# A change to a kernel

A Trainium2 kernel in raw Bass. Each change is traced through the code before it is run; then its result is given, and at the end why.

## The inputs

From the reference program:

~~~python
D_MODEL = 1024
BATCH = 1
SEQ = 256
DEPTH = 1
CHUNK = 64
D_SSM = D_MODEL // 2
SSM_GROUP = 16
N_GROUPS = D_SSM // SSM_GROUP
STATE = 64
N_HEADS = 8
HEAD_DIM = 64
D_ATTN = N_HEADS * HEAD_DIM
D_IN = D_SSM + 3 * D_ATTN
D_FF = 4 * D_MODEL
Q_BLOCK = 128
EPS = 1e-6
DT_MIN = 1e-3
DT_MAX = 1e-1
DEPTH_2 = 2
MLA_HEADS = 8
MLA_NOPE = 64
MLA_ROPE = 32
MLA_V = 64
MLA_Q_RANK = 256
MLA_KV_RANK = 128
NSA_HEADS = 8
NSA_KV_HEADS = 2
NSA_HPG = NSA_HEADS // NSA_KV_HEADS
NSA_HD = 64
NSA_ROT = NSA_HD // 4
L_CMP = 32
S_CMP = 16
CMP_HIDDEN = 128
L_SLC = 64
N_SEL = 16
WINDOW = 512
ROPE_THETA = 500000.0
D_FF_2 = 2816
ALPHA = (2 * DEPTH_2) ** 0.25
BETA = (8 * DEPTH_2) ** -0.25
LN_EPS = 1e-5
RMS_EPS = 1e-6
NEG = -1e30
BIG = 1e30
SPLITS = (MLA_Q_RANK, MLA_KV_RANK, MLA_ROPE, NSA_HEADS * NSA_HD, 6 * NSA_KV_HEADS * NSA_HD, 3 * NSA_HEADS, D_MODEL, D_MODEL)
D_IN_2 = sum(SPLITS)
_drawn_inputs = setup_inputs
def setup_inputs(seed=0):
    out = dict(first_inputs(seed))
    for name, value in second_inputs(seed + 1).items():
        if name != "x":
            out[name + "_2"] = value
    return out
def setup_inputs(seed=0):
    import zlib
    import numpy as np
    out = dict(_drawn_inputs(seed))
    spreads = {}
    factors = {'norm_mix': 5.144,
     'A_re': 64.0,
     'A_im': 3.159,
     'log_dt': 3.368,
     'B_re': 4.492,
     'B_im': 4.495,
     'C_re': 4.512,
     'C_im': 4.514,
     'b_glu': 8.0,
     'b_gate': 8.0,
     'norm_mlp': 3.25,
     'norm_final': 2.691,
     'q_norm_g_2': 8.0,
     'kv_norm_g_2': 8.0,
     'cmp_pe_k_2': 8.0,
     'cmp_k_w1_2': 3.432,
     'cmp_k_b1_2': 37.444,
     'cmp_k_w2_2': 3.366,
     'cmp_pe_v_2': 6.732,
     'cmp_v_b1_2': 8.0}
    for name, (base, spread) in spreads.items():
        noise = np.random.default_rng([zlib.crc32(name.encode()), seed]).standard_normal(out[name].shape)
        drawn = base * np.exp(spread * noise) if base else spread * noise
        out[name] = __import__('jax').numpy.asarray(drawn.astype(out[name].dtype))
    for name, factor in factors.items():
        out[name] = (out[name] * factor).astype(out[name].dtype)
    return out
~~~

## The kernel

This version passes the check below. Parts that the changes do not touch are left out, as marked.

~~~python
from contextlib import ExitStack
import numpy as np
import concourse.bass as bass
from concourse import mybir
F32 = mybir.dt.float32
F32R = mybir.dt.float32r
BF16 = mybir.dt.bfloat16
ALU = mybir.AluOpType
ACT = mybir.ActivationFunctionType
AX = mybir.AxisListType
P = 128
T = 256
NTT = T // P
D = 1024
KD = D // P
DS = 512
KS = DS // P
HEADS = 8
# ... lines 19 to 33 left out
Q_RANK, KV_RANK, ROPE_M = 256, 128, 32
# ... lines 35 to 63 left out
SLABS1 = FF1 // (2 * P)
# ... lines 65 to 87 left out
def plan():
    slabs, used, last = [], [0, 0, 0], [1, 2]
    def oldest():
        return 3 - sum(last)
    def add(what, part, slot=None):
        if slot is None:
            slot = oldest()
        slabs.append((what, part, slot, used[slot]))
        used[slot] += 1
# ... lines 97 to 99 left out
    def mark(name):
        where[name] = len(slabs)
# ... lines 102 to 120 left out
    for i in range(1, SLABS1):
        add("ff1", i, s)
        add("ff2", i - 1, d)
    add("ff2", SLABS1 - 1)
# ... lines 125 to 160 left out
    return slabs, where
def hybrid_ssm_attention_kernel(nc, a, out):
    slabs, where = plan()
    for n, (_, _, slot, _u) in enumerate(slabs):
        assert n == 0 or slabs[n - 1][2] != slot
# ... lines 166 to 168 left out
    for what, part, slot, _u in slabs:
        total[slot] += num_loads(what, part)
        loads_so_far.append(total[slot])
    with ExitStack() as ctx:
# ... lines 173 to 176 left out
        banks = ctx.enter_context(nc.psum_tensor("bank", [P, 8, 512], F32))
        bank = [banks[:, i, :] for i in range(8)]
# ... lines 179 to 186 left out
        bh = sb("bh", [P, KD, T], F32R)
        bl = sb("bl", [P, KD, T], F32R)
# ... lines 189 to 193 left out
        hid = sb("hid", [P, 2, T])
# ... lines 195 to 208 left out
        earlier = sb("earlier", [P, P], BF16)
# ... lines 210 to 226 left out
        used = [sem(f"used{i}") for i in range(3)]
        dve_chain, act_chain, pool_chain = sem("dve_chain"), sem("act_chain"), sem("pool_chain")
        dve_n, act_n, pool_n = [0], [0], [0]
# ... lines 230 to 256 left out
        gate_half, gate_sum = sem("gate_half"), sem("gate_sum")
        up_half_out, up_sum = sem("up_half_out"), sem("up_sum")
        hid_ready = sem("hid_ready")
        tile_done, tile_half = sem("tile_done"), sem("tile_half")
        hid_step = sem("hid_step")
# ... lines 262 to 265 left out
        def chain(eng, count, s, ins):
            count[0] += 1
            ins.then_inc(s, 1)
            eng.wait_ge(s, count[0])
# ... lines 270 to 275 left out
        def slab_loads(what, part, slot):
# ... lines 277 to 299 left out
            if what == "in2":
# ... lines 301 to 303 left out
                if i == 1:
                    n1, n2 = KV_RANK + ROPE_M, 3 * HEADS
                    v = slab_view(raw, slot, KD, n1 + n2)
                    return [(v[:, :, 0:n1], cols(w, C_KV, n1)), (v[:, :, n1:], cols(w, C_GN, n2))]
# ... lines 308 to 335 left out
        def sp_slab(sp, n, part=None, more=0):
            what, p0, slot, u = slabs[n]
            part = p0 if part is None else part
            if not (isinstance(more, int) and u + more == 0):
                sp.wait_ge(split[slot], more + u)
            for dst, src in slab_loads(what, part, slot):
                sp.dma_start(dst, src).then_inc(raw_full[slot], 16)
        def slab_pieces(buf, n, halves):
            what, part, slot, _u = slabs[n]
# ... lines 345 to 350 left out
        def act_round(act, n, more=0):
            what, part, slot, u = slabs[n]
            act.wait_ge(raw_full[slot], more * 16 + 16 * loads_so_far[n])
            if not (isinstance(more, int) and u + more == 0):
                act.wait_ge(used[slot], more + u)
            for src, dst in zip(slab_pieces(raw, n, False), slab_pieces(wh, n, True)):
                ins = act.copy(dst, src)
            ins.then_inc(rounded[slot], 1)
        def dve_split(dve, n, more=0):
            what, part, slot, u = slabs[n]
            dve.wait_ge(rounded[slot], more + u + 1)
            for src, upper, dst in zip(slab_pieces(raw, n, False), slab_pieces(wh, n, True), slab_pieces(wl, n, True)):
                ins = dve.tensor_tensor(dst, src, upper.bitcast(F32), ALU.subtract)
            ins.then_inc(split[slot], 1)
        def act_round_half(act, n, j):
            _w, _p, slot, u = slabs[n]
            if j == 0:
                act.wait_ge(raw_full[slot], 16 * loads_so_far[n])
                act.wait_ge(used[slot], u)
            c = slice(j * SLAB // 2, (j + 1) * SLAB // 2)
            ins = act.copy(wh[:, slot, c], raw[:, slot, c])
            if j == 1:
                ins.then_inc(rounded[slot], 1)
        def dve_split_quarter(dve, n, j):
            _w, _p, slot, u = slabs[n]
            if j == 0:
                dve.wait_ge(rounded[slot], u + 1)
            words = slab_words(_w, _p)
            c = slice(j * words // 4, (j + 1) * words // 4)
            ins = dve.tensor_tensor(wl[:, slot, c], raw[:, slot, c], wh[:, slot, c].bitcast(F32), ALU.subtract)
            if j == 3:
                ins.then_inc(split[slot], 1)
        def pe_slab(pe, n, more=0):
            slot, u = slabs[n][2:]
            pe.wait_ge(split[slot], more + u + 1)
            return slot
        def mm3(pe, o, wa, wb, xa, xb, start, stop, swap=False):
            for n, (w, x) in enumerate(((wa, xa), (wa, xb), (wb, xa))):
                if swap:
                    w, x = x, w
                mm = pe.matmul(o, w, x, start=start and n == 0, stop=stop and n == 2, skip_group_check=True)
            return mm
        zeros_t = zero_w[:, :].rearrange("p (a c) -> p a c", a=1).to_broadcast([P, T // P, P])
        def zero_bank(pe, b):
            for c in range(2):
                mm = pe.matmul(bank[b][:, c * T:(c + 1) * T], zero_w[:, :], zeros_t, start=c == 0, stop=True,
                               skip_group_check=True)
            return mm
        def rows_part(pe, slot, b0, xh, xl, k0, tt, half):
            t = slice(tt * P, (tt + 1) * P)
            for k in range(2):
                mm = mm3(pe, two(bank[b0 + 2 * tt + half]), xh[:, k0 + k, t], xl[:, k0 + k, t],
                         feats(slab_view(wh, slot, 2, D)[:, k, :], half), feats(slab_view(wl, slot, 2, D)[:, k, :], half), False, False)
            return mm
        def rows_pe(pe, slot, b0, xh, xl, k0, j):
            for tt in range(NTT):
                pe.wait_ge(seeded, 2 * (j - 1) + tt + 1)
                for half in range(2):
                    mm = rows_part(pe, slot, b0, xh, xl, k0, tt, half)
            mm.then_inc(used[slot], 1)
        def rows_two(pe, b0, j, wait_a, wait_b):
            slot_a, *a = wait_a()
            for half in range(2):
                rows_part(pe, slot_a, b0, *a, 0, half)
            slot_b, *b = wait_b()
            for half in range(2):
                rows_part(pe, slot_b, b0, *b, 0, half).then_inc(tok_half, 1)
            for half in range(2):
                mm = rows_part(pe, slot_a, b0, *a, 1, half)
            mm.then_inc(used[slot_a], 1)
            rows_part(pe, slot_b, b0, *b, 1, 0).then_inc(tok_half, 1)
            if j < J_LAST:
                turn_half(pe, j, 0)
            rows_part(pe, slot_b, b0, *b, 1, 1).then_inc(used[slot_b], 1)
        def ffn_pe(pe, n0, iters, has_up, ih0, j):
            per = 3 if has_up else 2
            net = net_index(j)
            def up_half(n, more, b, by_tile=False, turn=None):
                slot = pe_slab(pe, n, more)
                def upper(f, k):
                    return pe.matmul(two(bank[b + f]), slab_view(wh, slot, KD, WCOLS)[:, k, f * P:(f + 1) * P],
                                     u_parts[:, k, :, :], start=k == 0, stop=False, skip_group_check=True)
                def lower(f, k):
                    return pe.matmul(bank[b + f][:, 0:T], slab_view(wl, slot, KD, WCOLS)[:, k, f * P:(f + 1) * P], uh[:, k, :],
                                     start=False, stop=k == KD - 1, skip_group_check=True)
                for f in range(2):
                    for k in range(KD):
                        upper(f, k)
                    for k in range(KD):
                        mm = lower(f, k)
                    if by_tile and f == 0:
                        mm.then_inc(tile_done, 1)
                    if turn is not None and f == 0:
                        turn_product(turn)
                mm.then_inc(used[slot], 1)
            def turn_product(b):
                pe.wait_ge(hid_step, 2 * ih0 + 1)
                for f in range(2):
                    for tt in range(NTT):
# ... lines 450 to 459 stand in the diff
                rows_pe(pe, slot, 0, hh, hl, 0, j)
            def last_hidden(n, i, xh, xl):
                slot = pe_slab(pe, n)
                pe.wait_ge(hid_ready, i + ih0 + 1)
                return slot, xh, xl, 0
            if not has_up:
                pe.wait_ge(res_copy_act, 2)
            first_tokens(pe, n0, 4, j - 1)
            n1 = n0 + (2 if has_up else 1)
            if has_up:
                first_tokens(pe, n0 + 1, 6)
                pe.wait_ge(ffn_act, ih0 - SLABS1 + 1)
                gate(n1, turn=7)
            else:
                pe.wait_ge(res_copy_act, 4)
                gate(n1, b=6, turn=5)
            down(n1 + 1, 0)
            if has_up:
                up_half(n1 + 2, 0, 6)
            with pe.Fori(2, iters - 1, 1) as i:
                gate(n1, i - 1, i)
                down(n1 + 1, i - 1, i - 1)
# ... lines 482 to 489 stand in the diff
        def ffn_split(eng, do, n0, iters, has_up, epilogue, opening, then=None):
# ... lines 491 to 498 stand in the diff
            def turn(i, more, at):
                step(at, "gate", i, more)
                step(at + 1, "down", i - 1, more)
                if has_up:
                    step(at + 2, "up", i, more)
            opening()
            with eng.Fori(2, iters - 2, 1) as i:
                turn(i, i - 1, n1)
            turn(iters - 2, 0, n1 + per * (iters - 3))
            last = n1 + per * (iters - 2)
            do(eng, last + 2)
            epilogue("gate", last, iters - 1, 0)
            if last + 3 < len(slabs):
                do(eng, last + 3)
            if then is not None:
                then("gate", iters - 1)
            if has_up:
                epilogue("up", last + 1, iters - 1, 0)
                if last + 4 < len(slabs):
                    do(eng, last + 4)
            epilogue("down", last + per - 1, iters - 2, 0)
            epilogue("down", last + per, iters - 1, 0)
        def net_index(j):
            return 0 if j == 2 else gated_net(j) + 1
        def gated_net(j):
            return 2 * ((j - 3) // 3) + (j - 3) % 3 // 2
        gate_z, up_z = gates[:, 0:2, :], gates[:, 2:4, :]
        def halves(b):
            return [banks[:, b:b + 2, h * T:(h + 1) * T] for h in range(2)]
        def seed(act, j, b0, scale, tt):
            if b0 == 4:
                act.wait_ge(bank_zero, (j - 1) // 3 + 1)
            else:
                act.wait_ge(norm_out, parts_count(j - 1, 1, 1))
            if j == 2:
                act.wait_ge(res_copy_act, 4)
            for half in range(2):
                ins = act.activation(two(bank[b0 + 2 * tt + half]), feats(res_tok[:, tt, :], half), ACT.Copy, scale=scale)
            ins.then_inc(seeded, 1)
        def ffn_act_engine(act, n0, iters, has_up, ih0, j, scale):
            net = net_index(j)
            def epilogue(what, n, i, more):
                if what == "down":
# ... lines 542 to 551 stand in the diff
                    act.copy(up_z, halves(6)[1]).then_inc(up_half_out, 1)
                    return
                if not (isinstance(i, int) and i == 0):
                    act.wait_ge(hid_ready, i + ih0)
                b = 6 if isinstance(i, int) and i == 1 and not has_up else 4
                act.copy(gate_z, halves(b)[1]).then_inc(gate_half, 1)
            def silu(what, i):
                if what == "gate" and has_up:
                    act.wait_ge(gate_sum, i + (ih0 - net))
                    act.activation(act_out[:, :, :], gate_z, ACT.Silu).then_inc(ffn_act, 1)
            def first_step(n, function, s):
                wait_used(act, n)
                act.activation(act_out[:, :, :], two(bank[4]), function).then_inc(s, 1)
            def round_product(b):
                act.wait_ge(hid_turned, net + 1)
                act.copy(hh[:, :, :], two(bank[b])).then_inc(hid_step, 1)
            def opening_gated():
                act_round(act, n0 + 3)
                first_step(n0, ACT.Silu, ffn_act)
                act_round(act, n0 + 2)
                seed(act, j, 0, scale, 0)
                act_round(act, n0 + 4)
                round_product(7)
                epilogue("gate", n0 + 2, 1, 0)
                seed(act, j, 0, scale, 1)
                silu("gate", 1)
                act_round(act, n0 + 5)
                epilogue("up", n0 + 4, 1, 0)
                act_round(act, n0 + 6)
            def opening_plain():
                act_round(act, n0 + 2)
                first_step(n0, ACT.Relu, relu_done)
                for tt in range(NTT):
                    seed(act, j, 0, scale, tt)
                round_product(5)
                epilogue("gate", n0 + 1, 1, 0)
                act_round(act, n0 + 3)
                act_round(act, n0 + 4)
            ffn_split(act, act_round, n0, iters, has_up, epilogue, opening_gated if has_up else opening_plain, then=silu)
# ... lines 591 to 596 stand in the diff
                    dve.tensor_tensor(gate_z, gate_z, halves(b)[0], ALU.add).then_inc(gate_sum, 1)
                    if has_up or not (isinstance(i, int) and i == iters - 1):
                        return
                if has_up and what == "down":
                    return
                if not has_up and what == "down":
                    i = i + 1
                    if isinstance(i, int) and i >= iters - 1:
                        return
# ... lines 606 to 612 stand in the diff
                    dve.tensor_tensor(bl[:, 0, :], hid[:, 0, :], bh[:, 0, :].bitcast(F32), ALU.subtract)
                    dve.wait_ge(up_half_out, i + (ih0 - SLABS1 + 1 - net))
                    dve.tensor_tensor(up_z[:, 1, :], up_z[:, 1, :], bank[7][:, 0:T], ALU.add).then_inc(up_sum, 1)
                    dve.wait_ge(up_sum, i + (ih0 - SLABS1 + 1 - net))
                    dve.tensor_tensor(hid[:, 1, :], act_out[:, 1, :], up_z[:, 1, :], ALU.mult).then_inc(hid_step, 1)
                    dve.wait_ge(hid_step, 2 * i + (2 * ih0 + 1))
                    dve.tensor_copy(bh[:, 1, :], hid[:, 1, :]).then_inc(hid_step, 1)
                    dve.wait_ge(hid_step, 2 * i + (2 * ih0 + 2))
                    dve.tensor_tensor(bl[:, 1, :], hid[:, 1, :], bh[:, 1, :].bitcast(F32), ALU.subtract).then_inc(hid_ready, 1)
                    return
                if has_up:
                    dve.wait_ge(up_half_out, i + (ih0 - SLABS1 + 1 - net))
                    dve.tensor_tensor(up_z, up_z, halves(6)[0], ALU.add).then_inc(up_sum, 1)
                    dve.wait_ge(up_sum, i + (ih0 - SLABS1 + 1 - net))
                    dve.wait_ge(ffn_act, i + (ih0 - SLABS1 + 1))
                    dve.tensor_tensor(hid[:, :, :], act_out[:, :, :], up_z, ALU.mult).then_inc(hid_step, 1)
                else:
                    if what == "down":
                        slot, u = slabs[n][2:]
                        dve.wait_ge(used[slot], more + u + 1)
                    dve.wait_ge(gate_sum, i + (ih0 - net))
                    dve.scalar_tensor_tensor(out=hid[:, :, :], in0=gate_z, scalar=0.0, in1=gate_z,
                                             op0=ALU.max, op1=ALU.mult).then_inc(hid_step, 1)
                dve.wait_ge(hid_step, 2 * i + (2 * ih0 + 1))
                last = isinstance(i, int) and i == iters - 1
                xh, xl = (bh[:, 0:2, :], bl[:, 0:2, :]) if last else (hh[:, :, :], hl[:, :, :])
                dve.tensor_copy(xh, hid[:, :, :]).then_inc(hid_step, 1)
                dve.wait_ge(hid_step, 2 * i + (2 * ih0 + 2))
                dve.tensor_tensor(xl, hid[:, :, :], xh.bitcast(F32), ALU.subtract).then_inc(hid_ready, 1)
            def lower_product(b):
                dve.wait_ge(hid_step, 2 * ih0 + 2)
                dve.tensor_tensor(hl[:, :, :], two(bank[b]), hh[:, :, :].bitcast(F32), ALU.subtract).then_inc(hid_ready, 1)
            def opening_gated():
                dve_split(dve, n0 + 3)
                dve_split(dve, n0 + 2)
                wait_used(dve, n0 + 1)
                dve.wait_ge(ffn_act, ih0 - SLABS1 + 1)
                dve.tensor_tensor(hid[:, :, :], act_out[:, :, :], two(bank[6]), ALU.mult).then_inc(hid_step, 1)
                lower_product(7)
                dve_split(dve, n0 + 4)
                epilogue("gate", n0 + 2, 1, 0)
                dve_split(dve, n0 + 5)
                epilogue("up", n0 + 4, 1, 0)
                dve_split(dve, n0 + 6)
            def opening_plain():
                dve.wait_ge(relu_done, 1)
                dve.tensor_tensor(hid[:, :, :], act_out[:, :, :], act_out[:, :, :], ALU.mult).then_inc(hid_step, 1)
                dve_split(dve, n0 + 2)
                lower_product(5)
                epilogue("gate", n0 + 1, 1, 0)
                dve_split(dve, n0 + 3)
                epilogue("down", n0 + 2, 0, 0)
                dve_split(dve, n0 + 4)
            ffn_split(dve, dve_split, n0, iters, has_up, epilogue, opening_gated if has_up else opening_plain)
        BIG = ["mix1", "mlp1", "final1"] + [(w, l) for l in range(LAYERS) for w in ("fa", "mix", "fb")]
        BIG = {name: j for j, name in enumerate(BIG)}
        res_tok = res[:, :, :].rearrange("p k t -> p (k t)").rearrange("p (a d) -> p a d", a=NTT)
        y_tok = sq[:, :, :].rearrange("p k t -> p (k t)").rearrange("p (a d) -> p a d", a=NTT)
        gain_t, bias_t = (tmp[:, :, :].rearrange("p k t -> p (k t)")[:, i * D:(i + 1) * D] for i in range(2))
        def feats(x, half):
            return x[:, half * 512:(half + 1) * 512].rearrange("p (a c) -> p a c", a=2)
        def z_sums(j, tt, half):
            return bank[Z_BANK[j] + 2 * tt + half]
        def turned_tile(k):
            b = START_BANKS[k // 4]
            return banks[:, b:b + 2, (k % 4) * P:(k % 4 + 1) * P]
        def scaled_tile(k):
            return tmp[:, k % 4, :]
        def by_half(tile):
            return tile.rearrange("p (a t) -> p a t", a=NTT)
        Z_BANK = {j: 4 if j in (1, 4, 7) else 0 for j in range(1, 9)}
        START_BANKS = (6, 2)
        LAST_SLAB = [None, where["out1"] + 3, where["ffn1"] + 2 * SLABS1 - 1]
        for l in range(LAYERS):
            LAST_SLAB += [where[("fa", l)] + 3 * SLABS2 - 1, where[("out2", l)] + 3, where[("fb", l)] + 3 * SLABS2 - 1]
        def out_count(j, tt, half):
            return 4 * (j - 1) + 2 * tt + half + 1
        def parts_count(j, tt, half):
            return KD + out_count(j, tt, half)
        def turn_half(pe, j, tt):
# ... lines 693 to 699 left out
        def big_act(act, j, next_round, eps):
            def round_half(tt):
                c = slice(tt * P, (tt + 1) * P)
                for half in range(2):
                    act.wait_ge(turned, 2 + out_count(j, tt, half))
                    act.copy(uh[:, 4 * half:4 * half + 4, c],
                             bank[2 * tt + half].rearrange("p (k t) -> p k t", k=4)).then_inc(norm_h, 1)
            act.activation(affine[:, 0, 1:2], quarter[:, 1:2], ACT.Sqrt)
            for tt in range(NTT):
# ... lines 709 to 713 left out
                if j == 1:
                    for half in range(2):
                        act.wait_ge(tok_out, out_count(j, tt, half))
                        act.copy(res_tok[:, tt, half * 512:(half + 1) * 512], z_sums(j, tt, half)).then_inc(res_copy_act, 1)
# ... lines 718 to 726 left out
        def big_stats(dve, j, rms, tt):
            link = lambda ins: chain(dve, dve_n, dve_chain, ins)
# ... lines 729 to 735 left out
        def big_out(dve, j, rms, tt):
            link = lambda ins: chain(dve, dve_n, dve_chain, ins)
            if not rms:
                dve.wait_ge(tok_stats, 2 * j + tt + 1)
            for half in range(2):
                c = slice(half * 512, (half + 1) * 512)
                if not rms:
                    link(dve.scalar_tensor_tensor(out=y_tok[:, tt, c], in0=z_sums(j, tt, half), scalar=moments[:, tt, 0:1],
                                                  in1=gain_t[:, c], op0=ALU.subtract, op1=ALU.mult))
# ... lines 745 to 754 left out
        def big_lower(dve, j, tt):
            c = slice(tt * P, (tt + 1) * P)
            for half in range(2):
                k = slice(4 * half, 4 * half + 4)
                dve.wait_ge(norm_h, out_count(j, tt, half))
                dve.tensor_tensor(ul[:, k, c], bank[2 * tt + half].rearrange("p (k t) -> p k t", k=4),
                                  uh[:, k, c].bitcast(F32), ALU.subtract).then_inc(norm_out, 1)
# ... lines 762 to 771 left out
        def start_parts(dve):
            for k in range(KD):
                dve.wait_ge(norm_v, k + 1)
                v = scaled_tile(k)
                chain(dve, dve_n, dve_chain, dve.tensor_copy(uh[:, k, :], v))
                dve.tensor_tensor(ul[:, k, :], v, uh[:, k, :].bitcast(F32), ALU.subtract).then_inc(norm_out, 1)
# ... lines 778 to 802 left out
        def norm_act(act, idx, tb, kt, scale, y, o_h, meanwhile=None):
# ... lines 804 to 807 left out
            for k in range(kt):
                act.wait_ge(scaled, tb + k + 1)
                act.copy(o_h(k), y(k)).then_inc(small_h, 1)
        def norm_dve(dve, idx, tb, kt, gain, y, o_h, o_l):
            dve.wait_ge(root_done, idx + 1)
            chain(dve, dve_n, dve_chain, dve.reciprocal(rstd[:, :], rstd[:, :]))
            for k in range(kt + 2):
# ... lines 815 to 817 left out
                if k >= 2:
                    dve.wait_ge(small_h, tb + k - 1)
                    dve.tensor_tensor(o_l(k - 2), y(k - 2), o_h(k - 2).bitcast(F32), ALU.subtract).then_inc(small_out, 1)
# ... lines 821 to 837 left out
        c_nat = [flat(hid).rearrange("p (i a s) -> p i a s", i=4, a=2), flat(stat).rearrange("p (i a s) -> p i a s", i=4, a=2)]
# ... lines 839 to 864 left out
        def used_by(n):
            return slabs[n][2], slabs[n][3] + 1
        def wait_used(eng, n):
            slot, c = used_by(n)
            eng.wait_ge(used[slot], c)
        def lin_pe(pe, n, b, ready=None, kt=KD, c=WCOLS, tiles=2, xa=tile_u, xb=tile_l, inc=True):
# ... lines 871 to 881 left out
            if inc:
                mm.then_inc(used[slot], 1)
            return mm
        def first_tokens(pe, n, b, j=None):
# ... lines 886 to 896 left out
            mm.then_inc(used[slot], 1)
        def lin_quarter(pe, n, b, j):
            slot = slabs[n][2]
# ... lines 900 to 905 left out
            if j == 3:
                mm.then_inc(used[slot], 1)
        def lin_tokens(pe, n, b, c0, width, c, kt=KD, at=0, xa=uh, xb=ul):
            slot = slabs[n][2]
# ... lines 910 to 937 left out
        def b1_sp(sp):
# ... lines 939 to 959 left out
            with sp.Fori(1, SLABS1, 1) as i:
# ... lines 961 to 964 left out
            sp_slab(sp, n0 + 2 * SLABS1 - 1)
        def pool_consts(pool):
            def link(ins):
                chain(pool, pool_n, pool_chain, ins)
# ... lines 969 to 1003 left out
        def start_vectors(eng, names):
            for name in names:
# ... lines 1006 to 1011 left out
                eng.dma_start(rows_in[r0:r0 + src.shape[0], 0:P], src).then_inc(vec_in, 16)
# ... lines 1013 to 1026 left out
        def b1_dve_start(dve):
            link = lambda ins: chain(dve, dve_n, dve_chain, ins)
# ... lines 1029 to 1050 left out
            dve.tensor_tensor(wl[:, 0, c], raw[:, 0, c], wh[:, 0, c].bitcast(F32), ALU.subtract)
# ... lines 1052 to 1054 left out
        def b1_dve_params(dve):
            link = lambda ins: chain(dve, dve_n, dve_chain, ins)
# ... lines 1057 to 1062 left out
            link(dve.tensor_scalar(col(WHOLE), col(TURNS), ROUND, ROUND, ALU.add, ALU.subtract))
            dve.tensor_tensor(col(FRAC), col(TURNS), col(WHOLE), ALU.subtract).then_inc(prep_dve, 1)
        def b1_dve_factors(dve):
            link = lambda ins: chain(dve, dve_n, dve_chain, ins)
# ... lines 1067 to 1070 left out
            link(dve.tensor_scalar(col(ARE), col(ARE), 1.0, None, ALU.subtract))
# ... lines 1072 to 1082 left out
            TT(col(FIM), col(FIM), col(CT), ALU.subtract)
            TT(col(FIM), col(FIM), col(INV), ALU.mult)
        def b1_dve_inputs(dve):
            link = lambda ins: chain(dve, dve_n, dve_chain, ins)
# ... lines 1087 to 1092 left out
            TT(b_bar[0], b_bar[0], t0, ALU.subtract)
# ... lines 1094 to 1096 left out
        def b1_act_diag(act):
            act.wait_ge(zeroed, len(b_diag + c_t) + 1)
            act.wait_ge(b_bar_in, 1)
            for i in range(2):
                for g in range(2):
                    act.copy(b_diag[i][64 * g:64 * g + 64, :, 16 * g:16 * g + 16],
# ... lines 1103 to 1139 left out
        def dve_phase(dve, i):
            c, s = phase(i, 0), phase(i, 1)
            dve.wait_ge(ph_in, i + 1)
            chain(dve, dve_n, dve_chain, dve.tensor_scalar(c, s, ROUND, ROUND, ALU.add, ALU.subtract))
            dve.tensor_tensor(s, s, c, ALU.subtract).then_inc(ph_ready, 1)
        def act_phase(act, i):
            c, s = phase(i, 0), phase(i, 1)
            act.wait_ge(ph_ready, i + 1)
            chain(act, act_n, act_chain, act.activation(c, s, ACT.Abs))
            chain(act, act_n, act_chain, act.activation(s, s, ACT.Sin, scale=2 * PI))
# ... lines 1150 to 1176 left out
        def dve_state(dve, s):
            i, j = s // 4, s % 4
            link = lambda ins: chain(dve, dve_n, dve_chain, ins)
# ... lines 1180 to 1187 left out
            dve.tensor_tensor(hid[:, :, :], two(bank[s % 2]), sin2, ALU.mult).then_inc(bu_free, 1)
            dve.wait_ge(bu_free, s + 1)
            dve.tensor_tensor(stat[:, 0, :], act_out[:, 0, :], hid[:, 1, :], ALU.add)
            link(dve.tensor_tensor(stat[:, 1, :], act_out[:, 1, :], hid[:, 0, :], ALU.subtract))
# ... lines 1192 to 1240 left out
        def act_softplus(act, h):
            link = lambda ins: chain(act, act_n, act_chain, ins)
# ... lines 1243 to 1255 left out
        def act_o(act, j):
            act.wait_ge(av_done, 2 * j + 2)
            act.copy(bh[:, KS + j, :], bank[6][:, 0:T]).then_inc(o_half, 1)
        def dve_o(dve, j):
            dve.wait_ge(o_half, j + 1)
            dve.tensor_tensor(bl[:, KS + j, :], bank[6][:, 0:T], bh[:, KS + j, :].bitcast(F32), ALU.subtract).then_inc(o_taken, 1)
        def pe_slab1(pe, g, half=None):
            n, b = N_IN1 + g, 4 + g % 2
            slot = slabs[n][2]
# ... lines 1265 to 1279 left out
            if half != 0:
                mm.then_inc(used[slot], 1)
        def b1_pe(pe):
# ... lines 1283 to 1364 left out
            upper = lambda off: ((lambda k: bh[:, off + k, :]), (lambda k: bl[:, off + k, :]))
# ... lines 1366 to 1380 left out
            ffn_pe(pe, N_FFN1, SLABS1, False, 0, 2)
        def pe_up(pe, n0, r, ready_b, ready_a, free_banks):
            for q in range(4):
# ... lines 1384 to 1391 left out
                lin_pe(pe, n0 + q, 2 * (q % 2), None, KS, 512, 4,
                       lambda k, off=off: bh[:, off + k, :], lambda k, off=off: bl[:, off + k, :])
# ... lines 1394 to 1401 left out
        def act_up(act, n0, r, q):
            p = q // 2
            if q % 2:
                for f in range(2):
                    k = 4 * p + 2 * f
                    act.wait_ge(merged_sum, 4 * r + 2 * p + f + 1)
                    act.copy(uh[:, k:k + 2, :], merged[:, k:k + 2, :]).then_inc(merged_h, 1)
# ... lines 1409 to 1415 left out
        def dve_merge(dve, r, p, read):
# ... lines 1417 to 1420 left out
            for f, k in enumerate(two_tiles):
                dve.wait_ge(merged_h, 4 * r + 2 * p + f + 1)
                dve.tensor_tensor(ul[:, k, :], merged[:, k, :], uh[:, k, :].bitcast(F32), ALU.subtract).then_inc(merged_l, 1)
# ... lines 1424 to 1428 left out
        def act_evict(act, g):
            wait_used(act, N_IN1 + g)
            b = bank[4 + g % 2]
            if g < 2:
                act.copy(us[:, 2 * g:2 * g + 2, :], two(b)).then_inc(lin_free[g % 2], 1)
# ... lines 1434 to 1442 left out
        def b1_act(act):
            link = lambda ins: chain(act, act_n, act_chain, ins)
# ... lines 1445 to 1457 left out
            for half in range(2):
                c = slice(half * SLAB // 2, (half + 1) * SLAB // 2)
                act.copy(wh[:, 0, c], raw[:, 0, c]).then_inc((first_half, rounded[0])[half], 1)
# ... lines 1461 to 1538 left out
            for i in range(2):
                link(act.activation(us[:, 2 * i:2 * i + 2, :], us[:, 2 * i:2 * i + 2, :], ACT.Gelu_apprx_tanh))
                act.copy(bh[:, 2 * i:2 * i + 2, :], us[:, 2 * i:2 * i + 2, :]).then_inc(gelu_h, 1)
# ... lines 1542 to 1549 left out
            for i in range(2):
                act.wait_ge(glu_y, i + 1)
                act.copy(bh[:, 2 * i:2 * i + 2, :], us[:, 2 * i:2 * i + 2, :]).then_inc(glu_h, 1)
# ... lines 1553 to 1562 left out
            ffn_act_engine(act, N_FFN1, SLABS1, False, 0, 2, 0.5)
            big_act(act, 2, N_FFN1 + 2 * SLABS1 + 1, 1)
        def b1_dve(dve):
            link = lambda ins: chain(dve, dve_n, dve_chain, ins)
# ... lines 1567 to 1569 left out
            dve.tensor_tensor(wl[:, 0, c], raw[:, 0, c], wh[:, 0, c].bitcast(F32), ALU.subtract).then_inc(split[0], 1)
# ... lines 1571 to 1621 left out
            for i in range(2):
                dve.wait_ge(gelu_h, i + 1)
                dve.tensor_tensor(bl[:, 2 * i:2 * i + 2, :], us[:, 2 * i:2 * i + 2, :], bh[:, 2 * i:2 * i + 2, :].bitcast(F32),
                                  ALU.subtract).then_inc(gelu_l, 1)
# ... lines 1626 to 1634 left out
            for i in range(2):
                dve.wait_ge(glu_h, i + 1)
                dve.tensor_tensor(bl[:, 2 * i:2 * i + 2, :], us[:, 2 * i:2 * i + 2, :], bh[:, 2 * i:2 * i + 2, :].bitcast(F32),
                                  ALU.subtract).then_inc(glu_l, 1)
# ... lines 1639 to 1650 left out
            ffn_dve_engine(dve, N_FFN1, SLABS1, False, 0, 2)
            big_dve(dve, 2, True, N_FFN1 + 2 * SLABS1 + 1)
# ... lines 1653 to 1675 left out
        probs = [flat(hid)[:, 0:ATT], flat(act_out)[:, 0:ATT], late[:, 0:ATT], late[:, ATT:2 * ATT]]
        probs_t = [flat(stat)[:, 0:ATT], small[:, 768:768 + ATT], late[:, 2 * ATT:3 * ATT], late[:, 3 * ATT:4 * ATT]]
        p_cmp_t = small[0:N_CMP, 1344:3392]
        x_f = [flat(act_out)[:, 0:480], flat(hid)[:, 0:480]]
        x_halves = [[flat(t_)[:, 512 * i:512 * i + 480] for t_ in (bh, bl)] for i in range(2)]
# ... lines 1681 to 1783 left out
        def b2_pe(pe, l):
            nj = BIG[("fa", l)]
            ffn_pe(pe, where[("fa", l)], SLABS2, True, SLABS1 + 2 * l * SLABS2, nj)
            n0 = where[("in2", l)]
            first_tokens(pe, n0, 5, nj)
            for i in range(6):
# ... lines 1790 to 1797 left out
                slot = slabs[n][2]
                if i != 1:
                    lin_pe(pe, n, b)
                else:
# ... lines 1802 to 1809 left out
                    mm.then_inc(used[slot], 1)
# ... lines 1811 to 1834 left out
            mm.then_inc(used[slot], 1)
            pe_perm(pe, l, 3)
            pe.wait_ge(small_out, vt + 1)
            def cmp_hidden(i):
# ... lines 1839 to 1845 left out
                mm.then_inc(used[slot], 1)
# ... lines 1847 to 1871 left out
            mm.then_inc(used[slot], 1)
# ... lines 1873 to 1933 left out
            ffn_pe(pe, where[("fb", l)], SLABS2, True, SLABS1 + (2 * l + 1) * SLABS2, nj + 2)
# ... lines 1935 to 1944 left out
        def act_turned(act, l, p, e):
# ... lines 1946 to 1949 left out
            act.copy(probs_t[2 * (p % 2) + e], bank[2 + e][:, 0:ATT]).then_inc(t_taken, 1)
        def group_ends(p):
            return p < HEADS // 2 or (p - HEADS // 2) % 2 == 1
        def act_blocks(act, l, i):
# ... lines 1954 to 1957 left out
            for par in range(2):
                for g in range(KVH):
                    for half in range(2):
                        ins = act.copy(o[64 * par:64 * par + 64, 8 * half:8 * half + 8, g, :],
# ... lines 1962 to 1966 left out
        def b2_act(act, l):
            link = lambda ins: chain(act, act_n, act_chain, ins)
            nj = BIG[("fa", l)]
            ffn_act_engine(act, where[("fa", l)], SLABS2, True, SLABS1 + 2 * l * SLABS2, nj, 2 * ALPHA)
# ... lines 1971 to 1974 left out
            act.copy(vsw, bank[5].rearrange("p (a w d) -> p a w d", a=NTT, w=2)).then_inc(v_read, 1)
            for i in range(6):
# ... lines 1977 to 1985 left out
                if i == 0:
                    act.copy(cq, two(b)).then_inc(norm_in, 2)
                    idx, tb = norms[("q", l)]
                    norm_squares(act, tb, 2, lambda k: cq[:, k, :])
                elif i == 1:
                    act.copy(ckv, b[:, 0:T]).then_inc(norm_in, 1)
                    act.activation(gn_f, b[32:56, T:2 * T], ACT.Tanh, scale=0.5).then_inc(gn_in, 1)
                    act.copy(kpe, b[0:ROPE_M, T:2 * T]).then_inc(lin2[1], 1)
# ... lines 1994 to 2001 left out
                elif i == 4:
                    act.copy(rope_raw[r % 2][:, 0, :], b[:, 0:T])
                    act.copy(vc, b[:, T:2 * T]).then_inc(lin2[0], 2)
                else:
                    act.copy(rope_raw[r % 2], two(b)).then_inc(lin2[1], 1)
# ... lines 2007 to 2014 left out
            for i in range(2):
# ... lines 2016 to 2018 left out
                act.copy(ctok[i], bank[6 + i][0:2 * N_CMP, 0:P]).then_inc(ctok_in, 1)
            act_round(act, where[("ukv", l)] + 2)
            act.wait_ge(tok_done, l + 1)
            for tt in range(NTT):
                act.copy(vm[:, tt, :], bank[4 + tt][:, :]).then_inc(lin2[tt], 1)
# ... lines 2024 to 2028 left out
            for b in range(4):
                act.copy(km[0:HD, 2 * b:2 * b + 2, :], two(bank[b])[0:HD]).then_inc(km_k, 1)
# ... lines 2031 to 2035 left out
            for s in range(NP + 2):
# ... lines 2037 to 2046 left out
                if s >= 2 and group_ends(s - 2):
                    act.wait_ge(o_done, NU * l + 2 * (s - 1))
                    act.copy(bh[:, out_group(s - 2), :], bank[6][:, 0:T]).then_inc(o2_half, 1)
# ... lines 2050 to 2058 left out
            ffn_act_engine(act, where[("fb", l)], SLABS2, True, SLABS1 + (2 * l + 1) * SLABS2, nj + 2, 2 * ALPHA)
# ... lines 2060 to 2067 left out
        def dve_rope(dve, l, r):
            n = NROPE * l + r
            w = 1 if r == 2 else 2
            link = lambda ins: chain(dve, dve_n, dve_chain, ins)
# ... lines 2072 to 2084 left out
        def dve_weigh(dve, l, p, e):
            link = lambda ins: chain(dve, dve_n, dve_chain, ins)
# ... lines 2087 to 2097 left out
        def b2_dve(dve, l):
            link = lambda ins: chain(dve, dve_n, dve_chain, ins)
            TT = lambda o, x, y, op: link(dve.tensor_tensor(o, x, y, op))
            nj = BIG[("fa", l)]
            ffn_dve_engine(dve, where[("fa", l)], SLABS2, True, SLABS1 + 2 * l * SLABS2, nj)
# ... lines 2103 to 2105 left out
            for i in range(7):
# ... lines 2107 to 2121 left out
                if i >= 5:
# ... lines 2123 to 2128 left out
                    dve.tensor_tensor(x_halves[c][1], x_f[c], x_halves[c][0].bitcast(F32), ALU.subtract).then_inc(x_l, 1)
# ... lines 2130 to 2166 left out
            dve.tensor_tensor(s3, s3, bc3(c_sums[:, 0, :]), ALU.subtract).then_inc(cs_shift, 1)
# ... lines 2168 to 2174 left out
            for s in range(NP + 2):
# ... lines 2176 to 2187 left out
                if s >= 2 and group_ends(s - 2):
                    dve.wait_ge(o2_half, 8 * l + out_group(s - 2) + 1)
                    dve.tensor_tensor(bl[:, out_group(s - 2), :], bank[6][:, 0:T], bh[:, out_group(s - 2), :].bitcast(F32),
                                      ALU.subtract).then_inc(o2_taken, 1)
# ... lines 2192 to 2200 left out
            ffn_dve_engine(dve, where[("fb", l)], SLABS2, True, SLABS1 + (2 * l + 1) * SLABS2, nj + 2)
# ... lines 2202 to 2204 left out
        def dve_output(dve):
            link = lambda ins: chain(dve, dve_n, dve_chain, ins)
            dve.wait_ge(gain_in, gains_loaded(J_LAST))
            for tt in range(NTT):
# ... lines 2209 to 2211 left out
                for half in range(2):
                    dve.scalar_tensor_tensor(out=feats(y_tok[:, tt, :], half), in0=two(z_sums(J_LAST, tt, half)),
                                             scalar=moments[:, tt, 0:1], in1=feats(gain_t, half), op0=ALU.subtract, op1=ALU.mult)
# ... lines 2215 to 2275 left out
~~~

## The check

Each version is built for the chip and then run in the instruction-level simulator with its race detector on. The run must end, and the outputs must be finite and agree with the reference within bounds. A version can fail by a data race, a semaphore race, a deadlock, NaN or inf, wrong values, a read of memory that it has not written, or a refusal by the build. The simulator fills memory that was never written with NaN and refuses most reads of bytes that still belong to an earlier tile.

## Change 1, to the kernel above

~~~diff
--- before.py
+++ after.py
@@ -450,10 +450,10 @@
                         mm = pe.matmul(bank[b][:, f * T + tt * P:f * T + (tt + 1) * P], hid[:, tt, f * P:(f + 1) * P],
                                        ident[:, :], is_transpose=True, start=f + tt == 0, stop=True, skip_group_check=True)
                 mm.then_inc(hid_turned, 1)
-            def gate(n, more=0, i=None, b=4, turn=None):
+            def gate(n, more=0, i=None, b=4, turn=None, by_tile=False):
                 if i is not None:
                     pe.wait_ge(gate_sum, i + (ih0 - net - 1))
-                up_half(n, more, b, turn=turn)
+                up_half(n, more, b, by_tile, turn)
             def down(n, i, more=0):
                 slot = pe_slab(pe, n, more)
                 pe.wait_ge(hid_ready, i + ih0 + 1)
@@ -482,8 +482,9 @@
                 if has_up:
                     up_half(n1 + 2, i - 1, 6)
             n1 += per * (iters - 2)
-            gate(n1, 0, iters - 1)
+            gate(n1, 0, iters - 1, by_tile=not has_up)
             if has_up:
+                pe.wait_ge(up_sum, iters - 1 + (ih0 - SLABS1 - net))
                 up_half(n1 + 1, 0, 6, by_tile=True)
             rows_two(pe, 0, j, lambda: last_hidden(n1 + per - 1, iters - 2, hh, hl),
                      lambda: last_hidden(n1 + per, iters - 1, bh, bl))
@@ -491,8 +492,10 @@
             per = 3 if has_up else 2
             n1 = n0 + per - 1
             def step(n, what, i, more=0):
+                if has_up:
+                    do(eng, n + 2, more)
                 epilogue(what, n, i, more)
-                if n + 2 < len(slabs):
+                if not has_up:
                     do(eng, n + 2, more)
                 if then is not None:
                     then(what, i)
@@ -542,10 +545,17 @@
                     return
                 slot, u = slabs[n][2:]
                 if what == "up" and isinstance(i, int) and i == iters - 1:
-                    act.wait_ge(tile_done, gated_net(j) + 1)
+                    act.wait_ge(tile_done, net + 1)
                     act.copy(up_z[:, 0, :], bank[6][:, T:2 * T]).then_inc(tile_half, 1)
                     act.wait_ge(used[slot], more + u + 1)
                     act.copy(up_z[:, 1, :], bank[7][:, T:2 * T]).then_inc(up_half_out, 1)
+                    return
+                if not has_up and isinstance(i, int) and i == iters - 1:
+                    act.wait_ge(hid_ready, i + ih0)
+                    act.wait_ge(tile_done, net + 1)
+                    act.copy(gate_z[:, 0, :], bank[4][:, T:2 * T]).then_inc(tile_half, 1)
+                    act.wait_ge(used[slot], more + u + 1)
+                    act.copy(gate_z[:, 1, :], bank[5][:, T:2 * T]).then_inc(gate_half, 1)
                     return
                 act.wait_ge(used[slot], more + u + 1)
                 if what == "up":
@@ -591,6 +601,35 @@
         def ffn_dve_engine(dve, n0, iters, has_up, ih0, j):
             net = net_index(j)
             def epilogue(what, n, i, more):
+                if what == "gate" and not has_up and isinstance(i, int) and i == iters - 1:
+                    link = lambda ins: chain(dve, dve_n, dve_chain, ins)
+                    for f in range(2):
+                        if f == 0:
+                            dve.wait_ge(tile_half, net + 1)
+                        else:
+                            dve.wait_ge(gate_half, i + (ih0 - net))
+                        ins = dve.tensor_tensor(gate_z[:, f, :], gate_z[:, f, :], bank[4 + f][:, 0:T], ALU.add)
+                        if f == 1:
+                            ins.then_inc(gate_sum, 1)
+                            dve.wait_ge(gate_sum, i + (ih0 - net))
+                        else:
+                            link(ins)
+                        ins = dve.scalar_tensor_tensor(out=hid[:, f, :], in0=gate_z[:, f, :], scalar=0.0, in1=gate_z[:, f, :],
+                                                       op0=ALU.max, op1=ALU.mult)
+                        if f == 1:
+                            ins.then_inc(hid_step, 1)
+                            dve.wait_ge(hid_step, 2 * i + (2 * ih0 + 1))
+                        else:
+                            link(ins)
+                        ins = dve.tensor_copy(bh[:, f, :], hid[:, f, :])
+                        if f == 1:
+                            ins.then_inc(hid_step, 1)
+                            dve.wait_ge(hid_step, 2 * i + (2 * ih0 + 2))
+                        else:
+                            link(ins)
+                        ins = dve.tensor_tensor(bl[:, f, :], hid[:, f, :], bh[:, f, :].bitcast(F32), ALU.subtract)
+                    ins.then_inc(hid_ready, 1)
+                    return
                 if what == "gate":
                     dve.wait_ge(gate_half, i + (ih0 - net))
                     b = 6 if isinstance(i, int) and i == 1 and not has_up else 4
@@ -606,7 +645,7 @@
                 if has_up and isinstance(i, int) and i == iters - 1:
                     link = lambda ins: chain(dve, dve_n, dve_chain, ins)
                     dve.wait_ge(ffn_act, i + (ih0 - SLABS1 + 1))
-                    dve.wait_ge(tile_half, gated_net(j) + 1)
+                    dve.wait_ge(tile_half, net + 1)
                     link(dve.tensor_tensor(up_z[:, 0, :], up_z[:, 0, :], bank[6][:, 0:T], ALU.add))
                     link(dve.tensor_tensor(hid[:, 0, :], act_out[:, 0, :], up_z[:, 0, :], ALU.mult))
                     link(dve.tensor_copy(bh[:, 0, :], hid[:, 0, :]))
~~~

### Trace

1. The hunks in order.
   - `gate` takes `by_tile` and passes it to `up_half`.
   - The PE tail passes `by_tile=not has_up` (banks 4/5, `tile_done`). In the gated nets it adds a wait on `up_sum` before the last up (banks 6/7).
   - `step` puts `do(eng, n + 2, more)` before the epilogue for gated nets and drops the `len(slabs)` test there.
   - The ACT epilogue has a `tile_done` target of `net + 1` and a new plain last gate in two copies (`gate_z`, `tile_half`, `gate_half`).
   - The DVE epilogue has a new plain last gate by tile (`gate_z`, `hid`, `bh`, `bl`).
   - The DVE gated `tile_half` target becomes `net + 1`.

2. Counts of `tile_done` and `tile_half`. `net_index(2)` is 0 and each later net is `gated_net(j) + 1`. The plain net now adds one increment to each semaphore, so its target is 1. The first gated net adds the second, and its target is 1 + 1 = 2. Every net increments each exactly once, outside any loop, and both the ACT and DVE gated waits were changed. The targets match.

3. Positional call `up_half(n, more, b, by_tile, turn)` against `def up_half(n, more, b, by_tile=False, turn=None)`: same order. Gates with `turn=7` or `turn=5` leave `by_tile` False. The increment sits on `lower(f=0, k=KD-1)`, the last write of bank `b`. TensorE matmuls complete in program order, so bank 4 is whole at `tile_done`.

4. Does moving the split ahead of the epilogue drop an order that PE needed? In the old tail, PE ran gate(iters-1) and then up(iters-1). Its slab is `last + 1 = at + 4`, whose split came after the up epilogue of iters-2 on DVE, so `split` implied that banks 6/7 had been read. The new order breaks that implication, since the split of `at + 4` is now issued before `dve.tensor_tensor(up_z, up_z, halves(6)[0], ALU.add)`. The added wait must replace it. With g gated nets before, `ih0 = SLABS1 + g*SLABS2` and `net = g + 1`, so trip i finishes `up_sum` at i + g*(SLABS2-1). The new target is iters-1 + g*SLABS2 - g - 1 = iters-2 + g*(SLABS2-1), exactly the up of iters-2. For g = 0 and iters = 11 it is 9; for g = 1 it is 19. ACT's read of the other halves precedes through `up_half_out`. That closes the tail.

5. The same question inside the loop, at i = 2, a middle i, and iters-2. PE runs gate(i), down(i-1), up(i). Gate waits for `gate_sum` of i-1, which frees banks 4/5. Down waits for `hid_ready` of i-1, which DVE raises after its `up_sum` of i-1, so up(i) finds banks 6/7 read. At i = 2 this is `epilogue("up", n0 + 4, 1, 0)` in the opening. Trip 1's up comes after `down(n1 + 1, 0)`, whose `hid_ready` follows the reads of banks 6 and 7 by `lower_product(7)`. No loop bank leans on `split` alone.

6. Can early rounding overwrite `wh` or `wl` under a matmul? `act_round` waits for `used[slot]` before writing `wh`; `dve_split` waits for `rounded[slot]`, which follows that wait. These waits travel with the call. Raw reloads wait for `split`. The gated part of the plan is left out; `oldest()` rotates three slots, and per = 3 agrees with the one-per-trip `more`.

7. Deadlock from the new order. At gate(i), slab n, ACT rounds n+2 after used of n-1, which is up(i-1). PE reaches it with `hid_ready` of i-2 and splits already made. Next, n+3 needs gate(i) used, which needs `gate_sum` of i-1, done. Then n+4 needs down(i-1) used, which needs `hid_ready` of i-1, raised by DVE in the previous trip. DVE issues splits n+2, gate, n+3, n+4, up; ACT issues rounds in the same places. ACT's gate epilogue waits for `hid_ready` of i-1 and silu for `gate_sum` of i; DVE reaches both before needing round n+3. In the tail PE waits for `up_sum` of iters-2: DVE gets there after split `at + 4`, whose round needs up(iters-2) used, issued by PE before that wait. No cycle. The opening stops at split n0+6 and the i = 2 gate step handles n0+7, as before. The dropped length test is harmless, since the largest index is `last + 1`, an existing slab.

8. Is `hh` overwritten while down(i-1) reads it? DVE writes it after `up_half_out` of i; ACT raised that after used of up(i), which follows down(i-1) on PE. Likewise `up_z` is rewritten only after ACT's earlier wait for `hid_ready` of i-1 in the gate epilogue. Neither depended on the position of `do`.

9. Plain tail, iters = 16, ih0 = 0, net = 0. ACT waits for `hid_ready` 15: the opening gives 1 and i = 1..14 give 15. Trip 14 produces it in its down step after down(13) is used, which PE issues before gate(15), so the wait is reachable. It also protects `gate_z` and `hid` from the reads of trip 14. `bank[4][:, T:2 * T]` into `gate_z[:, 0, :]` and bank 5 into index 1 agree with `halves(4)[1]`.

10. DVE, f = 0: waits for `tile_half` 1, adds bank 4's first half while PE may write bank 5, a different bank. The add, square and copy are each chained, so the reads that follow are ordered. f = 1: `gate_half` is 15, `gate_sum` goes to 15 and is waited for, `hid_step` stood at 30 and goes to 31 and 32, and the waits are 2*15+1 and 2*15+2. `hid_ready` becomes 16, PE's target i + ih0 + 1. The f = 0 `bl` write carries no increment. It precedes several waited VectorE instructions; VectorE's queue is strict FIFO, and the Trainium skill's VectorE page says one intervening DVE op removes the staleness it measured. PE therefore sees it after `hid_ready`.

11. Does the early return skip anything? The old route added, raised `gate_sum` once, then `hid_step` twice and `hid_ready` once; all are kept. The later down epilogue still turns i into 15 and returns. `bh[:, 0:2]` and `bl[:, 0:2]` are the same destinations as before, now written after `tile_done`, which is on PE's queue after the earlier matmuls that read them. Each add takes one PSUM input and writes SBUF, which the Trainium skill's PSUM page allows.

12. Bank 4 reuse by the next net's `first_tokens(pe, n0, 4, j - 1)` comes after `rows_two`, whose second hidden wait is `hid_ready` 16, after both DVE reads and ACT's copies.

13. Weighing: no fault was followed to an end. The riskiest new access is PE's last gated write of banks 6/7, no longer covered by `split`; `pe.wait_ge(up_sum, iters - 1 + (ih0 - SLABS1 - net))` closes it with the exact count. The left-out gated slab order and SP code are the remaining risk. The forecast is a pass.

Verdict before the run: it passes the check (chance of passing: 88 in 100).

### Result

The version passed the check. It also gave the right result on a Trainium2 chip.

## Why change 1 passed

A near version failed with a data race:

~~~text
PsumBankConflict: PSUM bank conflict (core 0): PE WRITE(bank) and the earlier Activation READ(bank) both use PSUM bank 6, partitions 0-31, and nothing orders them: the earlier instruction is Activation instruction #309 and engine PE is only synchronized with Activation instructions through #308.
Prior Instruction I-1142 : ACT TensorCopy wait:S[used0]>=34 out=[dt.float32@gates_set+512:[[4096, 128], [1, 512]]] in=[dt.float32@bank_set+3328:[[4096, 128], [512, 2], [1, 256]]]  update:S[up_half_out]++1
[cut]
~~~

From that version to this one (the hunks that bear on the fault; 4 others are left out):

~~~diff
--- before.py
+++ after.py
@@ -483,6 +483,7 @@
                     up_half(n1 + 2, i - 1, 6)
             n1 += per * (iters - 2)
-            gate(n1, 0, iters - 1)
+            gate(n1, 0, iters - 1, by_tile=not has_up)
             if has_up:
+                pe.wait_ge(up_sum, iters - 1 + (ih0 - SLABS1 - net))
                 up_half(n1 + 1, 0, 6, by_tile=True)
             rows_two(pe, 0, j, lambda: last_hidden(n1 + per - 1, iters - 2, hh, hl),
~~~

Moving `do(eng, n + 2, more)` ahead of the gated epilogue is most dangerous at PE's last up. That matmul overwrites banks 6 and 7, with no `down(...)`, and so no `hid_ready` wait, between it and the previous up. In the kernel before the change, the split of its slab (`last + 1`) was issued after the up epilogue of iters-2. PE's wait on `split` therefore also implied that ACT and DVE had read both banks. The moved call removes that.

The near version already had the move but lacked `pe.wait_ge(up_sum, iters - 1 + (ih0 - SLABS1 - net))`. Its message names a PE write to bank 6 and an earlier ACT read that increments `up_half_out`, from offset 3328 = 6·512 + 256. This is `act.copy(up_z, halves(6)[1])`. The PE instruction is not printed; it is likely the last up, because the up before it sits behind a down.

The added wait asks for iters-2 + g(SLABS2-1), g being the gated nets already finished. This is the value DVE reaches after its own read at iters-2, which followed ACT's copy through `up_half_out`. The deciding rule, from the message and the PSUM page, is that two engines' accesses to one bank and quadrant must be ordered.

The trace in hindsight. The forecast was right. Step 4 decided it: it found the lost implication of `split` and recounted the target, 9 for g = 0 and 19 for g = 1, with iters = 11.

A false phrase in step 5: "the reads of banks 6 and 7 by `lower_product(7)`". That call reads `two(bank[7])` only; bank 6 is read just before it by the `hid` product with `two(bank[6])`. Both precede the `hid_ready` increment, so the conclusion stands.

Steps 6 and 11 lean partly on left-out lines: the gated slab plan and the earlier matmuls that read `bh` and `bl`. The simulator pass settles those doubts, and the deadlock doubt of step 7, for the checker; the right chip result is separate evidence for that run.

To carry over. When a slab's split is moved ahead of an epilogue that reads PSUM, check each later matmul into those banks for another wait that covers the reads, above all in the peeled tail where the intervening stage is missing.
